# A change to a kernel

A Trainium2 kernel in Tile. Each change is traced through the code before it is run; then its result is given, and at the end why.

## The inputs

From the reference program:

~~~python
D_MODEL = 2048
BATCH = 1
SEQ = 512
DEPTH = 1
DEC_BATCH = 8
DEC_SEQ = 16
PAST_LEN = 512
CHUNK = 64
Q_BLOCK = 128
A_HEADS = 8
A_DK = 64
A_DV = 2 * A_DK
A_WIDTH = A_HEADS * A_DV
B_HEAD = 64
B_WIDTH = D_MODEL - A_WIDTH
B_HEADS = B_WIDTH // B_HEAD
W_RANK = 64
A_RANK = 64
G_RANK = 128
RW_COLS = 3 * B_WIDTH + W_RANK + A_RANK + G_RANK
RW_SPLITS = [B_WIDTH, 2 * B_WIDTH, 3 * B_WIDTH, 3 * B_WIDTH + W_RANK, 3 * B_WIDTH + W_RANK + A_RANK]
IN_COLS = 3 * A_WIDTH + RW_COLS
D_FF = 5632
FFN_CONV = 3
EPS = 1e-6
GN_EPS = 64e-5
kernel_name = 'hymba_diffattn_rwkv7_convffn_stream'
_first_inputs = setup_inputs
_narrow_inputs = setup_inputs
~~~

The reference program's inputs, by name, type and shape:

~~~text
x_prompt: float32 [1, 512, 2048]
x_sample: float32 [8, 16, 2048]
c_prompt: float32 [1, 2048]
c_sample: float32 [8, 2048]
cache_k: float32 [1, 8, 512, 8, 128]
cache_v: float32 [1, 8, 512, 8, 128]
state_wkv: float32 [1, 8, 16, 64, 64]
state_shift: float32 [1, 8, 3328]
state_ffn_conv: float32 [1, 8, 2, 11264]
w_ada: float32 [1, 2048, 12288]
b_ada: float32 [1, 12288]
g_pre_mix: float32 [1, 2048]
g_post_mix: float32 [1, 2048]
g_pre_ffn: float32 [1, 2048]
g_post_ffn: float32 [1, 2048]
w_in: float32 [1, 2048, 6400]
lam_q1: float32 [1, 64]
lam_k1: float32 [1, 64]
lam_q2: float32 [1, 64]
lam_k2: float32 [1, 64]
g_subln: float32 [1, 128]
mu_shift: float32 [1, 3328]
w0: float32 [1, 1024]
w_w2: float32 [1, 64, 1024]
a0: float32 [1, 1024]
w_a2: float32 [1, 64, 1024]
w_g2: float32 [1, 128, 1024]
k_k: float32 [1, 1024]
k_a: float32 [1, 1024]
r_k: float32 [1, 16, 64]
ln_x_w: float32 [1, 1024]
ln_x_b: float32 [1, 1024]
w_out: float32 [1, 2048, 2048]
w_up: float32 [1, 2048, 11264]
w_conv_ffn: float32 [1, 3, 11264]
w_down: float32 [1, 5632, 2048]
~~~

## The kernel

This version passes the check below. Parts that the changes do not touch are left out, as marked.

~~~python
import math
from contextlib import ExitStack
import concourse.bass as bass
import concourse.tile as tile
from concourse import mybir
from concourse._compat import with_exitstack
F32 = mybir.dt.float32
F16 = mybir.dt.float16
I32 = mybir.dt.int32
AF = mybir.ActivationFunctionType
ALU = mybir.AluOpType
AX = mybir.AxisListType
P = 128
D = 2048
KD = 16
TP = 512
NS = 8
TS = 16
T = TP + NS * TS
HN = ((0, 384), (384, 640))
HF = ((320, 640), (0, 320))
HL = ((256, 640), (0, 256))
DFF = 5632
NPAIR = DFF // P
SECS = (6, 6, 6, 6, 6, 4, 4, 6)
HT = T // 2
NPE = 3
NP0 = 1
WS = 2
WO = 2
WH = 4
YI = 5
RING = 4
NE = 2
EPS = 1e-6
GN_EPS = 64e-5
SW = 64.0
SH = 16.0
INV = 1.0 / (SW * SH)
XG = 2
NKW = 10
PF = ((), (1, 3, 5), (1, 3, 5))
PQ = ((3, 6), (), range(8), range(8), range(0, 8, 2))
PA = (0, 2, 4, 6)
YP = (range(0, KD, 2), (0, 2, 5, 7, 10, 12, 15))
W0 = (16.0, 20.0)
IW = (3.5, 4.0, 3.5, 3.5)
TCX = dict(schedule_with_timeline_sim=True)
LAM_INIT = 0.8 - 0.6 * math.exp(-0.3 * 0)
C_DEC = math.exp(-0.5)
V_BADA = 0
V_GPM = 96
V_GPO = 112
V_GPF = 128
V_GPOF = 144
V_MU = 160
V_W0 = 186
V_A0 = 194
V_KK = 202
V_KA = 210
V_RK = 218
V_LNW = 226
V_LNB = 234
V_GSUB = 242
NV = V_GSUB + 1
C_BONE = 0
C_MP = 128
C_MS = 192
C_SM = 256
C_NEG = 258
C_LM = 514
C_E16 = 516
NC = 532
C_ST = NC
C_DP = 0
C_DS = 64
C_SEL = 144
NST = 153
C_ID = NC + NST
# ... lines 80 to 89 left out
    same = s[:, None] // 16 == t[None, :] // 16
# ... lines 91 to 109 left out
class Interleave:
    SLACK = (0.4, 0.4, 0.4, 0.4)
    class Task:
        def __init__(self, gen, prio, t):
            self.gen, self.prio, self.t, self.want, self.held, self.send = gen, prio, t, None, [], None
    def __init__(self):
        self.on = False
        self.clk = 0.0
        self.busy = {"A": [], "V": [], "P": []}
        self.eng = {"A": 0.0, "V": 0.0, "P": 0.0}
        self.cur = None
        self.tasks = []
        self.mk = None
        self.busy_pump = False
    def start(self, banks):
        self.on = True
        self.free_at = {b: 0.0 for b in banks}
        self.pinned = set()
    def off(self):
        self.on = False
    def pe(self, cost):
        self.clk += cost
        if self.cur:
            self.cur.t = self.clk + 0.2
    def op(self, e, cost):
        s = max(self.cur.t if self.cur else 0.0, self.clk)
        q = self.busy[e] = [z for z in self.busy[e] if z[1] > self.clk]
        for b0, b1 in q:
            if s + cost <= b0:
                break
            s = max(s, b1)
        q.append((s, s + cost))
        q.sort()
        self.eng[e] = q[-1][1]
        if self.cur:
            self.cur.t = s + cost + 0.12
    def wait(self, us):
        if self.cur:
            self.cur.t = max(self.cur.t, self.clk) + us
    def spawn(self, gen, prio, t=None):
        if t is None:
            t = self.cur.t if self.cur else self.clk
        self.tasks.append(self.Task(gen, prio, t))
        self.tasks.sort(key=lambda z: z.prio)
    def take(self):
        b = min((b for b in self.free_at if b not in self.pinned), key=lambda b: self.free_at[b])
        self.pinned.add(b)
        return b
    def unpin(self, b):
        self.pinned.discard(b)
        self.free_at[b] = self.cur.t if self.cur else self.clk
    def ready(self, z, now):
        w = z.want
        if callable(w):
            return w()
        slack = self.SLACK[z.prio]
        if z.t + slack > now:
            return False
        n = w[1] if isinstance(w, tuple) else (w or 0)
        return n <= sum(1 for b, t in self.free_at.items() if b not in self.pinned and t + slack <= now)
# ... lines 170 to 191 left out
    def pump(self):
        if not self.on or self.cur:
            return
        go = True
        while go:
            go = False
            for z in list(self.tasks):
                if self.ready(z, self.clk):
                    self.resume(z)
                    go = True
                    break
    def step(self):
        assert self.tasks
        self.pump()
        self.clk += 0.1
    def drain(self, cond):
        while not cond():
            self.step()
@with_exitstack
def layer_kernel(ctx: ExitStack, tc: tile.TileContext, xT, cT, vecs, consts, lamv, wada1, wada2,
# ... lines 212 to 215 left out
    def nm(s):
        uid[0] += 1
        return f"{s}_{uid[0]}"
    S = Interleave()
    MUL, ADD, SUB = ALU.mult, ALU.add, ALU.subtract
    def free(o):
        n = 1
        for d in o.shape[1:]:
            n *= d
        return n
    def mm(out, lhsT, rhs, start, stop):
        nc.tensor.matmul(out, lhsT, rhs, start=start, stop=stop, skip_group_check=True)
        n = free(out)
        if rhs.dtype == F16:
            S.pe(n / 2400 + 0.002)
        else:
            m = out.shape[0]
            S.pe(max(64, n) * 4 / 2400 / (4 if m <= 32 else 2 if m <= 64 else 1) + 0.005)
    def act(out, in_, func, scale=1.0, bias=0.0, accum=None):
        if accum is None:
            nc.scalar.activation(out, in_, func, scale=scale, bias=bias)
        else:
            nc.scalar.activation(out, in_, func, scale=scale, bias=bias, accum_out=accum)
        S.op("A", free(out) * 0.838e-3 + 0.09)
        if S.cur:
            S.cur.t += 0.13
    def tt(out, a, b, op):
        nc.vector.tensor_tensor(out, a, b, op)
        S.op("V", free(out) * 1.04e-3 + 0.07)
    def pt(out, a, b, op):
        nc.gpsimd.tensor_tensor(out, a, b, op)
        S.op("P", free(out) * 2.16e-3 + 0.13)
    def ts(out, a, s1, s2=None, op0=ALU.mult, op1=None):
        if op1 is None:
            nc.vector.tensor_scalar(out, a, s1, None, op0)
        else:
            nc.vector.tensor_scalar(out, a, s1, s2, op0, op1)
        S.op("V", free(out) * 0.55e-3 + 0.07)
    def stt(out, a, s, b, op0, op1):
        nc.vector.scalar_tensor_tensor(out, a, s, b, op0, op1)
        S.op("V", free(out) * 1.04e-3 + 0.07)
    def cpy(out, a, psum=False):
        nc.vector.tensor_copy(out, a)
        S.op("V", free(out) * (1.04e-3 if psum else 0.55e-3) + 0.07)
    def rec(out, a):
        nc.vector.reciprocal(out, a)
        S.op("V", free(out) * 6.5e-3 + 0.07)
    def rmax(out, a):
        nc.vector.reduce_max(out, a, axis=AX.X)
        S.op("V", free(a) * 1.04e-3 + 0.07)
    def rsum(out, a):
        nc.vector.reduce_sum(out, a, axis=AX.X)
        S.op("V", free(a) * 1.04e-3 + 0.07)
    def tp(out, a):
        nc.vector.transpose(out=out, in_=a)
        S.op("V", free(out) * 1.04e-3 + 0.07)
    cp = ctx.enter_context(tc.tile_pool(name="cp", bufs=1))
    dr = ctx.enter_context(tc.tile_pool(name="dr", bufs=1, space=bass.MemoryType.DRAM))
    pp = ctx.enter_context(tc.tile_pool(name="pp", bufs=1, space=bass.MemoryType.PSUM))
    wp = ctx.enter_context(tc.tile_pool(name="wp", bufs=1))
    ap_ = ctx.enter_context(tc.tile_pool(name="ap", bufs=1))
    def bank(i):
        return pp.tile([P, 512], F32, tag=f"b{i}", name=nm("ps"))
    S.mk = bank
    class Rot:
        def __init__(self, ids):
            self.ids, self.i = ids, 0
        def __call__(self):
            b = bank(self.ids[self.i % len(self.ids)])
            self.i += 1
            return b
    ident = cp.tile([P, P], F32, name="ident")
    ones = cp.tile([P, 1], F32, name="ones")
    ggm = cp.tile([P, KD, 9], F32, name="ggm")
    gsf = cp.tile([P, KD, 9], F32, name="gsf")
    shf = cp.tile([P, KD, 9], F32, name="shf")
    ggf = cp.tile([P, KD, 9], F32, name="ggf")
    mxd = [dr.tile([P, 2, T], F16, name=f"mxd{i}") for i in range(KD)]
    x1d = dr.tile([P, KD, T], F32, name="x1d")
    def split(hl, st, n, sw=SW):
        act(hl[:, 0, :n], st[:, :n], AF.Copy, scale=sw)
        stt(hl[:, 1, :n], st[:, :n], sw, hl[:, 0, :n], MUL, SUB)
    wpools, whpools = [(wp, "ws", WS)], [(wp, WH)]
    def wtile():
        uid[1] += 1
        pool, tag, bufs = wpools[uid[1] % len(wpools)]
        return pool.tile([P, 1024], F32, tag=tag, bufs=bufs, name=nm("ws"))
    def whtile():
        uid[2] += 1
        pool, bufs = whpools[uid[2] % len(whpools)]
        return pool.tile([P, 2, 1024], F16, tag="wh", bufs=bufs, name=nm("wh"))
    def unit(src, n):
        st = wtile()
        nc.sync.dma_start(st[:, :n], src)
        hl = whtile()
        split(hl, st, n)
        return hl
    def gstep(ps, it, rhs, n0, n1, first, last):
        hl, kk, k = it
        n = n1 - n0
        wh_, wl_ = hl[:, 0, kk * P:(kk + 1) * P], hl[:, 1, kk * P:(kk + 1) * P]
        rh, rl = rhs(k, 0, n0, n1), rhs(k, 1, n0, n1)
        mm(ps[:, :n], wh_, rh, first, False)
        mm(ps[:, :n], wh_, rl, False, False)
        mm(ps[:, :n], wl_, rh, False, last)
    def gemm(ps, order, rhs, n0, n1):
        for i, it in enumerate(order):
            gstep(ps, it, rhs, n0, n1, i == 0, i == len(order) - 1)
            S.pump()
    def rsqrt(out, src, pool, tag):
        shp = list(src.shape)
        y = pool.tile(shp, F32, tag=tag + "y", name=nm("rsy"))
        t = pool.tile(shp, F32, tag=tag + "t", name=nm("rst"))
        hx = pool.tile(shp, F32, tag=tag + "h", name=nm("rsh"))
        ts(t.bitcast(I32), src.bitcast(I32), 1, None, ALU.arith_shift_right)
        ts(y.bitcast(I32), t.bitcast(I32), -1, 0x5F3759DF, MUL, ADD)
        ts(hx, src, -0.5)
        for it in range(3):
            tt(t, y, y, MUL)
            tt(t, t, hx, MUL)
            stt(out if it == 2 else y, t, 1.5, y, ADD, MUL)
    def split_act(hl, src, n0, n1):
        act(hl[:, 0, n0:n1], src, AF.Copy)
        tt(hl[:, 1, n0:n1], src, hl[:, 0, n0:n1], SUB)
    def sv(ap2):
        return ap2.rearrange("p (s t) -> p s t", t=TS)
    def sb(v):
        return v.unsqueeze(2).broadcast_to([P, NS, TS])
    hT = ap_.tile([P, KD, 2, T], F16, tag="A", name="hT")
    def rh_h(k, part, n0, n1):
        return hT[:, k, part, n0:n1]
    START = (49, 48, 24, 32, 40)
    mix_pool = ctx.enter_context(ExitStack())
    mc = mix_pool.enter_context(tc.tile_pool(name="mc", bufs=1))
    cst = mc.tile([P, NC], F32, name="cst")
    vec = mc.tile([P, NV], F32, name="vec")
    cta = mc.tile([P, KD, 32], F32, name="cta")
    ssh = mc.tile([P, 26, NS], F32, name="ssh")
    sho = mc.tile([P, 26, 9], F32, name="sho")
    w0h = mc.tile([P, 8], F32, name="w0h")
    a0h = mc.tile([P, 8], F32, name="a0h")
    nkk_v = mc.tile([P, 8], F32, name="nkk_v")
    ka2 = mc.tile([P, 8], F32, name="ka2")
    kb2 = mc.tile([P, 8], F32, name="kb2")
    gsub = mc.tile([P, 1], F32, name="gsub")
    lam = mc.tile([P, 1], F32, name="lam")
    dpl = mc.tile([P, 64], F32, name="dpl")
    dsl = mc.tile([P, 80], F32, name="dsl")
    lpa = mix_pool.enter_context(tc.tile_pool(name="lpa", bufs=1))
    def ext_tile():
        return lpa.tile([P, 1 + TP + NS * (TS + 1)], F32, tag="ext", bufs=3, name=nm("ext"))
    def ext_s(e):
        return e[:, 1 + TP:].rearrange("p (s t) -> p s t", t=TS + 1)
    def ext_mix(pool, e, idx, tag, x=None):
        es = ext_s(e)
        if x is None:
            x = pool.tile([P, T], F32, tag=tag, name=nm(tag))
# ... lines 373 to 389 left out
    with ExitStack() as sx:
        sp = sx.enter_context(tc.tile_pool(name="sp", bufs=1))
        cin = sp.tile([P, KD, 9], F32, name="cin")
        cs0 = sp.tile([P, NST], F32, name="cs0")
        gsm = sp.tile([P, KD, 9], F32, name="gsm")
        shm = sp.tile([P, KD, 9], F32, name="shm")
        lam_in = sp.tile([P, 4, 64], F32, name="lam_in")
        xg = [sp.tile([P, XG, T], F32, name=f"x_{j}") for j in range(KD // XG)]
# ... lines 398 to 401 left out
        nc.scalar.dma_start(vec, vecs)
        nc.scalar.dma_start(ident, consts[:, C_ID:C_ID + P])
        nc.scalar.dma_start(cst, consts[:, 0:NC])
        nc.scalar.dma_start(cs0, consts[:, C_ST:C_ST + NST])
        nc.scalar.dma_start(lam_in, lamv)
        nc.scalar.dma_start(ssh, sshT)
        nc.vector.memset(ones, 1.0)
        nc.gpsimd.memset(cta, 0.0)
        cth = sp.tile([P, KD, 9], F32, name="cth")
        act(cth, cin, AF.Tanh, scale=0.5)
        ts(cth, cth, 0.5, 0.5, MUL, ADD)
        tt(cta[:, :, 0:9], cth, cin, MUL)
        acc = sp.tile([P, T], F32, name="sqs")
        for j in range(KD):
            sq = acc if j == 0 else sp.tile([P, T], F32, tag="sq", bufs=3, name=nm("sq"))
# ... lines 417 to 422 left out
        ms = sp.tile([P, 5], F32, name="ms")
        rs = sp.tile([P, 5], F32, name="rs")
        ts(ms, stb[:, 0:5], 1.0 / D, EPS, MUL, ADD)
        rsqrt(rs, ms, sp, "rq")
        rb = sp.tile([P, T], F32, name="rb")
        for n0, n1 in HN:
# ... lines 429 to 432 left out
        b1 = sp.tile([P, KD], F32, name="b1")
        g16 = sp.tile([P, KD], F32, name="g16")
# ... lines 435 to 443 left out
        def modulation(j):
            ab = abs_[:, 256 * (j % 2):256 * (j % 2) + 256]
            for a in range(4):
                w = sp.tile([P, 1024], F32, tag="wa", bufs=8, name=nm("wa"))
# ... lines 448 to 451 left out
            asb = sp.tile([P, 256], F32, tag="asb", bufs=2, name=nm("asb"))
# ... lines 453 to 458 left out
        def modulated(j):
            xn = sp.tile([P, T], F32, tag="xn", bufs=2, name=nm("xn"))
            tt(xn, xs[j], rb, MUL)
            hf = sp.tile([P, T], F32, tag="hf", bufs=2, name=nm("hf"))
            act(hf[:, 0:TP], xn[:, 0:TP], AF.Identity, scale=gsm[:, j, 0:1], bias=shm[:, j, 0:1])
            tt(sv(hf[:, TP:T]), sv(xn[:, TP:T]), sb(gsm[:, j, 1:9]), MUL)
            tt(sv(hf[:, TP:T]), sv(hf[:, TP:T]), sb(shm[:, j, 1:9]), ADD)
            split_act(hT[:, j], hf, 0, T)
        def units_of(u):
            for cis in (START[0:2], START[2:4], START[4:5]):
                st, n = wtile(), 512 * len(cis)
                for i, ci in enumerate(cis):
                    nc.sync.dma_start(st[:, 512 * i:512 * i + 512], winT[ci, :, u * 512:u * 512 + 512])
                hl = whtile() if n == 1024 else sp.tile([P, 2, 512], F16, tag="wq", bufs=2, name=nm("wq"))
                split(hl, st, n)
                for i, ci in enumerate(cis):
                    units0[u, ci] = (hl, 4 * i)
# ... lines 476 to 479 left out
        for j in range(KD):
            if j + 2 < KD:
                modulation(j + 2)
            if j + 1 < KD:
                modulated(j + 1)
            if j % 4 == 0 and j < 12:
                units_of(j // 4 + 1)
            for n, ci in enumerate(START):
# ... lines 488 to 490 left out
                for r in range(2):
                    o = pbank[ci][:, 0:TP] if r == 0 else sbank[ci]
                    n0, n1 = (0, TP) if r == 0 else (TP, T)
                    first = j == 0 and (r == 0 or n == 0)
                    mm(o, wh_, rh_h(j, 0, n0, n1), first, False)
                    mm(o, wh_, rh_h(j, 1, n0, n1), False, False)
# ... lines 497 to 503 left out
        lpr = sp.tile([P, 2, 64], F32, name="lpr")
        lsm = sp.tile([P, 2], F32, name="lsm")
        tt(lpr, lam_in[:, 0:4:2, :], lam_in[:, 1:4:2, :], MUL)
        nc.vector.reduce_sum(lsm, lpr, axis=AX.X)
        act(lsm, lsm, AF.Exp)
        stt(lam, lsm[:, 0:1], LAM_INIT, lsm[:, 1:2], ADD, SUB)
        lco = sp.tile([P, 2], F32, name="lco")
        lam1 = sp.tile([P, 1], F32, name="lam1")
        ts(lam1, lam, -1.0, -1.0, MUL, ADD)
        for j in range(2):
            stt(lco[:, j:j + 1], cst[:, C_LM + j:C_LM + j + 1], lam1, ones[:, 0:1], MUL, ADD)
        ts(dpl, cs0[:, C_DP:C_DP + 64], lco[:, 0:1])
        ts(dsl, cs0[:, C_DS:C_DS + 80], lco[:, 1:2])
        sg = lpa.tile([P, 2, T], F16, name="SG")
        tw = lpa.tile([P, 2, T], F16, name="TW")
        def parts_of(hl, x):
            act(hl[:, 0], x, AF.Copy, scale=SH)
            stt(hl[:, 1], x, SH, hl[:, 0], MUL, SUB)
        for ci in START:
# ... lines 523 to 531 left out
            elif ci == 48:
                x = ext_mix(sp, e, ci - 24, "x48")
                act(x[0:64, :], x[0:64, :], AF.Tanh)
                hl = sp.tile([P, 2, T], F16, name="twhl")
# ... lines 536 to 541 left out
    lp = mix_pool.enter_context(tc.tile_pool(name="lp", bufs=1, reuse_waits="tile"))
# ... lines 543 to 546 left out
    fl = set()
    def in_chunk(ci, evac):
        us = [unit(winT[ci, :, u * 1024:(u + 1) * 1024], 1024) for u in range(2)]
        order = [(us[k // 8], k % 8, k) for k in range(KD)]
        for h, (n0, n1) in enumerate(HN):
            ps = gb()
            gemm(ps, order, rh_h, n0, n1)
            evac(h, n0, n1, ps)
    def rw_in(ci):
        e = ext_tile()
        def ev(h, n0, n1, ps):
            if h == 0:
                act(e[:, 1:385], ps[:, 0:384], AF.Copy, scale=INV)
            else:
                act(e[:, 385:513], ps[:, 0:128], AF.Copy, scale=INV)
                act(ext_s(e)[:, :, 1:TS + 1], sv(ps[:, 128:256]), AF.Copy, scale=INV)
        in_chunk(ci, ev)
        return e
    HS = (slice(0, 64), slice(64, 128))
    QH = tuple(slice(32 * q, 32 * q + 32) for q in range(4))
    HB = (slice(0, 32), slice(64, 96))
    HK = (slice(32, 64), slice(96, 128))
    HB16 = (slice(0, 16), slice(64, 80))
    NB = 10
    wrow = lp.tile([P, 20], F32, name="wrow")
    nc.vector.memset(wrow, 1.0)
    zer = lp.tile([P, T], F32, tag="pts", name="zer")
    nc.vector.memset(zer, 0.0)
    tds = [dr.tile([2 * NB, 32, 2, 32], F32, name=f"td{i}") for i in range(3)]
# ... lines 576 to 580 left out
    def on_halves(pst, fn):
        for (n0, n1), ps in zip(HN, pst):
            fn(ps[:, :n1 - n0], n0, n1)
    mt_, direct = [], set()
    def mixed(k, n0, n1, src, tile_):
        if mt_:
            direct.add((k, n0))
            split_act(mt_[0][:, k], src, n0, n1)
        else:
            hl = tile_().rearrange("p (u t) -> p u t", u=2)
            split_act(hl, src, 0, n1 - n0)
            nc.gpsimd.dma_start(mxd[k][:, :, n0:n1], hl)
    class Seg:
        def __init__(self):
            self.AR = lp.tile([P, NB, 64], F32, tag="AR", bufs=3, name=nm("AR"))
            self.GB = lp.tile([P, NB, 128], F32, tag="GB", bufs=3, name=nm("GB"))
            self.VT = lp.tile([P, NB, 64], F32, tag="VT", bufs=3, name=nm("VT"))
    def rwkv(c, er, ek, ev):
        if c:
            yield lambda: ("rest", c - 1, 1) in fl
        bk = lp.tile([P, 20, 2, 32], F32, tag="bk", name=nm("bk"))
# ... lines 602 to 609 left out
        lw = lp.tile([P, 3, P], F32, tag="t2", name=nm("lw"))
        nc.sync.dma_start(lw, lora[c])
        L0 = lp.tile([P, T], F32, tag="L0", name=nm("L0"))
        L1 = lp.tile([P, T], F32, tag="L1", name=nm("L1"))
        th = bk[:, :, 0, :]
        nk = lp.tile([P, T], F32, tag="nk", name=nm("nk"))
        t2 = lp.tile([P, T], F32, tag="t2", name=nm("t2"))
        dcol = lp.tile([P, 24], F32, tag="dcol", bufs=2, name=nm("dcol"))
        bo = lp.tile([P, T], F32, tag="bo", bufs=2, name=nm("bo"))
        S.wait(3.0 if c else W0[1])
        wl = lp.tile([P, 3, P], F16, tag="lora", name=nm("lora"))
        wg = lp.tile([P, 2, P], F16, tag="lorg", bufs=2, name=nm("lorg"))
# ... lines 622 to 626 left out
        def lora_mm(ps, z, n0, n1):
            mm(ps, wl[:, z], tw[:, z, n0:n1], True, False)
            mm(ps, wl[HS[z], 2], tw[HS[z], z, n0:n1], False, True)
# ... lines 630 to 646 left out
        act(Dc, L1, AF.Exp, scale=-0.5 * C_DEC)
        act(Rc, L1, AF.Exp, scale=0.5 * C_DEC)
# ... lines 649 to 651 left out
        sq = lp.tile([P, T], F32, tag="t2", name=nm("sq"))
# ... lines 653 to 657 left out
        nrm = lp.tile([P, 5, 2], F32, tag="nrm", name=nm("nrm"))
# ... lines 659 to 662 left out
        act(v32(t2), th, AF.Identity, scale=ka2[:, c:c + 1], bias=kb2[:, c:c + 1])
# ... lines 664 to 669 left out
        def bonus():
            pst = yield 2
            on_halves(pst, lambda ps, n0, n1: mm(ps, cst[:, C_BONE:C_BONE + P], t2[:, n0:n1], True, True))
            on_halves(pst, lambda ps, n0, n1: tt(bo[:, n0:n1], xv[:, n0:n1], ps, MUL))
            fl.add(("bonus", c))
        S.spawn(bonus(), 1)
        S.spawn(chain(c, wg, dcol, bo), 0)
        for s in range(2):
# ... lines 678 to 681 left out
            AR, GB, VT = sg_.AR, sg_.GB, sg_.VT
# ... lines 683 to 693 left out
            BT = bk[:, NB * s:NB * s + NB]
            tt(BT, BT, v32(Rc[:, tk]).unsqueeze(2).broadcast_to([P, NB, 2, 32]), MUL)
            BT = BT.rearrange("p b u t -> p b (u t)")
# ... lines 697 to 705 left out
            gd = dr.tile([2 * NB, 32, 32], F32, tag="gd", bufs=3, name=nm("gd"))
# ... lines 707 to 738 left out
    def inverse(c, s, gd):
        GB, VT = segs[c, s].GB, segs[c, s].VT
        td = tds[(2 * c + s) % 3]
        S.wait(IW[0])
        yield 0
        if c or s:
            yield lambda: ("inv", 2 * c + s - 1) in fl
        AU = lp.tile([4 * NB, 16, 16], F32, tag="AU", name=nm("AU"))
        TU = lp.tile([4 * NB, 2, 16, 16], F32, tag="TU", name=nm("TU"))
# ... lines 748 to 750 left out
        X = TU[:, 0]
        tuf = TU.rearrange("p u t j -> p (u t j)")
        nc.gpsimd.memset(tuf, 0.0)
        nc.gpsimd.memset(tuf[:, 0:256:17], 1.0)
        S.wait(IW[1])
        yield 0
        for k in range(15):
            n, m = 15 - k, k + 1
            tm = lp.tile([4 * NB, 64], F32, tag="fs", name=nm("fs"))
# ... lines 760 to 770 left out
        fl.add(("inv", 2 * c + s))
        S.wait(IW[2])
        yield 0
        for h in range(2):
            nc.sync.dma_start(VT[HB[h]], td[NB * h:NB * h + NB].rearrange("b t u j -> t b (u j)"))
        S.wait(IW[3])
        yield 0
        ps, = yield 1
        UT = lp.tile([P, NB, 16], F32, tag="UT", name=nm("UT"))
# ... lines 780 to 801 left out
    def first(sg_, i, pc, rhs_s, rhs_v, start):
        for h in range(2):
            mm(pc[HS[h]], sg_.AR[HS[h], i, :], rhs_s(h), start, False)
        for h in range(2):
            mm(pc[HB[h]], sg_.GB[HK[h], i, 0:32], rhs_v(h), False, True)
    def streams(c, dcol):
        sn = lp.tile([P, NS, 64], F32, tag="sn", name=nm("sn"))
# ... lines 809 to 811 left out
        GB, VT = sg_.GB, sg_.VT
        XV = lp.tile([P, 4, 2, 64], F32, tag="t3", name=nm("XVs"))
# ... lines 814 to 820 left out
        for h in range(2):
            nc.gpsimd.tensor_tensor(XV[HK[h]], vrep[HK[h]], m4[HK[h]], MUL)
            tt(XV[HB[h]], pc[HB[h]], m4[HB[h]], MUL)
        S.wait(1.0)
        yield 0
        for q in range(4):
# ... lines 827 to 834 left out
        tm = lp.tile([P, 4, 64], F32, tag="ytm", name=nm("ytm"))
# ... lines 836 to 842 left out
    def chain(c, wg, dcol, bo):
# ... lines 844 to 846 left out
        St = lp.tile([P, 64], F32, tag="S", bufs=3, name=nm("S"))
        nc.gpsimd.memset(St, 0.0)
        yield lambda: ("seg", c, 0) in fl
        for b in range(16):
# ... lines 851 to 860 left out
            GB, VT = sg_.GB, sg_.VT
# ... lines 862 to 871 left out
            S2 = lp.tile([P, 64], F32, tag="S", bufs=3, name=nm("S"))
# ... lines 873 to 878 left out
            if b % 8 == 7:
                if b == 7:
                    if c:
                        yield lambda: ("gn", c - 1) in fl
                    ytks[c] = ytk = lp.tile([P, 10, 64], F32, tag="ytk", name=nm("ytk"))
# ... lines 884 to 901 left out
        sq = lp.tile([P, T], F32, tag="t3", name=nm("sqy")).rearrange("p (b v) -> p b v", v=64)
        vs = lp.tile([P, 10], F32, tag="vs", name=nm("vs"))
        vr = lp.tile([P, 10], F32, tag="vr", name=nm("vr"))
# ... lines 905 to 914 left out
        ys = lp.tile([P, T], F32, tag="ys", name=nm("ys"))
# ... lines 916 to 920 left out
        act(ys, ys, AF.Identity, scale=vec[:, V_LNW + c:V_LNW + c + 1], bias=vec[:, V_LNB + c:V_LNB + c + 1])
        tt(ys, ys, bo, ADD)
        pst = yield 2
        def gate_mm(ps, n0, n1):
            mm(ps, wg[:, 0], sg[:, 0, n0:n1], True, False)
            mm(ps, wg[:, 0], sg[:, 1, n0:n1], False, False)
            mm(ps, wg[:, 1], sg[:, 0, n0:n1], False, True)
# ... lines 928 to 930 left out
        mixed(8 + c, 0, T, ys, lambda: lp.tile([P, T], F32, tag="t3", name=nm("hl")).bitcast(F16))
        fl.add(("out", c))
    qbd = [lp.tile([P, NS, 32], F32, name=f"qbd{i}") for i in range(2)]
    for z in qbd:
        nc.vector.memset(z, 0.0)
    def softmax(s_ps, n, pt, D_out, dmask, extra):
        mx = lp.tile([P, 2], F32, tag="mx", bufs=3, name=nm("mx"))
        sm = lp.tile([P, 2], F32, tag="sm", bufs=3, name=nm("sm"))
        rmax(mx[:, 0:1], s_ps)
        if extra is not None:
            rmax(mx[:, 1:2], extra)
            tt(mx[:, 0:1], mx[:, 0:1], mx[:, 1:2], ALU.max)
        ts(mx[:, 0:1], mx[:, 0:1], -0.125)
        act(pt[:, 0:n], s_ps, AF.Exp, scale=0.125, bias=mx[:, 0:1], accum=sm[:, 0:1])
        if extra is not None:
            act(pt[:, n:n + P], extra, AF.Exp, scale=0.125, bias=mx[:, 0:1], accum=sm[:, 1:2])
            tt(sm[:, 0:1], sm[:, 0:1], sm[:, 1:2], ADD)
        rec(sm[:, 0:1], sm[:, 0:1])
        ts(D_out, dmask, sm[:, 0:1])
        S.wait(1.1)
    def sub_norm(osb, n, tag):
        ssq = lp.tile([P, n], F32, tag="ssq" + tag, name=nm("ssq"))
        rr = lp.tile([P, n], F32, tag="rr" + tag, name=nm("rr"))
        for i in range(n):
            jk = lp.tile([P, P], F32, tag="jk", name=nm("jk"))
            act(jk, osb[:, i, :], AF.Square, accum=ssq[:, i:i + 1])
        ts(ssq, ssq, 1.0 / P, EPS, MUL, ADD)
        rsqrt(rr, ssq, lp, "aq" + tag)
        dgs = []
        for i in range(n):
            dg = lp.tile([P, P], F32, tag="dga" + tag, bufs=2, name=nm("dga"))
            ts(dg, ident, rr[:, i:i + 1])
            dgs.append(dg)
        S.wait(0.7)
        return dgs
    ring_src = [src for h in range(8) for g in range(2)
                for src in [ckT[h, 4 * g + i] for i in range(4)] + [cvN[h, g, k] for k in range(4)]]
    ring = []
    def ring_fill(n):
        if n < len(ring_src):
            z = lp.tile([P, 512], F32, tag="ckv", bufs=RING, name=nm("ckv"))
            src = ring_src[n]
            nc.sync.dma_start(z if len(src.shape) == 2 else z.rearrange("p (i d) -> p i d", d=P), src)
            ring.append((z, max(S.clk, S.cur.t if S.cur else 0.0) + 4.0))
    for n in range(RING):
        ring_fill(n)
    def attn_streams(h, qb, kT, vtk):
        osb = lp.tile([P, 2, P], F32, tag="osbs", name=nm("osbs"))
        for g in range(2):
            n0 = 16 * h + 8 * g
            spi, = yield ("pin", 1)
            sps = bank(spi)
            for i in range(4):
                while S.cur.t < ring[n0 + i][1]:
                    S.cur.t = ring[n0 + i][1]
                    yield 0
                mm(sps[32 * i:32 * i + 32, :], qb[:, 4 * g + i, :], ring[n0 + i][0], True, True)
                ring_fill(n0 + i + RING)
            sp2, = yield 1
            for i in range(4):
                mm(sp2[32 * i:32 * i + 32, 0:P], qb[:, 4 * g + i, :], kT[:, TP:T], True, True)
            nw = lp.tile([P, P], F32, tag="nw", name=nm("nw"))
            tt(nw, sp2[:, 0:P], cst[:, C_NEG + g * P:C_NEG + (g + 1) * P], ADD)
            pt = lp.tile([P, T], F32, tag="pts", name=nm("pts"))
            Dm = lp.tile([P, 80], F32, tag="Dms", name=nm("Dms"))
            softmax(sps, 512, pt, Dm, dsl, nw)
            S.unpin(spi)
            aps, = yield 1
            for k in range(5):
                mm(aps[:, k * 80:k * 80 + 80], pt[:, k * P:(k + 1) * P], Dm, True, True)
            aT = lp.tile([P, 5, 80], F32, tag="aTs", name=nm("aTs"))
            act(aT, aps[:, 0:400].rearrange("p (k q) -> p k q", q=80), AF.Copy)
            opi, = yield ("pin", 1)
            ops = bank(opi)
            for k in range(4):
                while S.cur.t < ring[n0 + 4 + k][1]:
                    S.cur.t = ring[n0 + 4 + k][1]
                    yield 0
                cvt = ring[n0 + 4 + k][0].rearrange("p (i d) -> p i d", d=P)
                for i in range(4):
                    mm(ops[32 * i:32 * i + 32, 0:P], aT[:, k, 16 * i:16 * i + 32], cvt[:, i, :], k == 0, False)
                ring_fill(n0 + 4 + k + RING)
            for i in range(4):
                mm(ops[32 * i:32 * i + 32, 0:P], aT[:, 4, 16 * i:16 * i + 32], vtk[:, 4, :], False, True)
            act(osb[:, g, :], ops[:, 0:P], AF.Copy)
            S.unpin(opi)
        dgs = sub_norm(osb, 2, "s")
        tp, = yield 1
        for i in range(2):
            mm(tp[:, i * P:(i + 1) * P], osb[:, i, :], dgs[i], True, True)
        om = lp.tile([P, NS * TS], F32, tag="oms", name=nm("oms"))
        act(sv(om), tp[:, 0:256].rearrange("p (s t) -> p s t", t=32)[:, :, 0:16], AF.Copy, scale=gsub[:, 0:1])
        mixed(h, TP, T, om, lambda: lp.tile([P, 2 * NS * TS], F16, tag="hls", name=nm("hls")))
        fl.add(("as", h))
    def attn_prompt(h, g, osb, qT, kT, vtk):
        for q in range(g, 8, 2):
            n = 64 * (q + 1)
            sps, = yield 1
            for m in range(2):
                mm(sps[HS[m], 0:n], qT[HS[m], 64 * q:64 * q + 64], kT[HS[m], 0:n], True, True)
            pt = lp.tile([P, 512], F32, tag=f"ptp{g}", name=nm("ptp"))
            Dm = lp.tile([P, 64], F32, tag=f"Dmp{g}", name=nm("Dmp"))
            softmax(sps[:, 0:n], n, pt, Dm, dpl, None)
            aps, = yield 1
            nkt = (n + 127) // P
            for k in range(nkt):
                kw = min(P, n - k * P)
                mm(aps[0:kw, k * 64:k * 64 + 64], pt[:, k * P:k * P + kw], Dm, True, True)
            aT = lp.tile([P, 4, 64], F32, tag=f"aTp{g}", name=nm("aTp"))
            full = n // P
            if full:
                cpy(aT[:, 0:full, :], aps[:, 0:full * 64].rearrange("p (k q) -> p k q", q=64), psum=True)
            if full < nkt:
                cpy(aT[0:64, full, :], aps[0:64, full * 64:full * 64 + 64], psum=True)
            r = HS[q % 2]
            ops, = yield 1
            for k in range(nkt):
                kw = min(P, n - k * P)
                mm(ops[r, 0:P], aT[0:kw, k, :], vtk[0:kw, k, :], k == 0, k == nkt - 1)
            act(osb[r, q // 2, :], ops[r, 0:P], AF.Copy)
        fl.add(("apq", h, g))
    def attn_prompt_end(h, osb):
        yield lambda: ("apq", h, 0) in fl and ("apq", h, 1) in fl
        om = ext_tile() if h == ALT else lp.tile([P, T], F32, tag="vT", name=nm("om"))
        for i0 in (0, 2):
            dgs = sub_norm(osb[:, i0:i0 + 2, :], 2, "p")
            tp, = yield 1
            for i in range(2):
                mm(tp[:, i * P:(i + 1) * P], osb[:, i0 + i, :], dgs[i], True, True)
            act(om[:, i0 * P:(i0 + 2) * P], tp[:, 0:256], AF.Copy, scale=gsub[:, 0:1])
        mixed(h, 0, TP, om[:, 0:TP], lambda: lp.tile([P, TP], F32, tag="ptp0", name=nm("hlp")).bitcast(F16))
        fl.add(("ap", h))
    attended = lambda h: ("as", h) in fl and ("ap", h) in fl
    ALT = 6
    def attention(h, qb, qT, kT, vT):
        if h:
            yield lambda: attended(h - 1)
        vtk = lp.tile([P, 5, P], F32, tag="vtk", name=nm("vtk"))
        for i0, i1 in ((0, 4), (4, 5)):
            ps, = yield 1
            for i in range(i0, i1):
                mm(ps[:, (i - i0) * P:(i - i0 + 1) * P], vT[:, i * P:(i + 1) * P], ident, True, True)
            act(vtk[:, i0:i1, :], ps[:, 0:(i1 - i0) * P].rearrange("p (i d) -> p i d", d=P), AF.Copy)
        osb = lp.tile([P, 4, P], F32, tag="osbp", name=nm("osbp"))
        for g in range(2):
            S.spawn(attn_prompt(h, g, osb, qT, kT, vtk), 2)
        S.spawn(attn_prompt_end(h, osb), 2)
        S.spawn(attn_streams(h, qb, kT, vtk), 2)
        yield 0
    def attn_in(h):
        qb = qbd[h == ALT]
        if h == ALT:
            vT, kT, qT = (ext_tile()[:, 0:n] for n in (T, T, TP))
        else:
            qT = lp.tile([P, TP], F32, tag="qT", name=nm("qT"))
            kT = lp.tile([P, T], F32, tag="kT", name=nm("kT"))
            vT = lp.tile([P, T], F32, tag="vT", name=nm("vT"))
        def ev_q(hf, n0, n1, ps):
            if hf == 0:
                act(qT[:, 0:384], ps[:, 0:384], AF.Copy, scale=INV)
            else:
                act(qT[:, 384:512], ps[:, 0:128], AF.Copy, scale=INV)
                for m in range(2):
                    act(qb[HS[m], :, 16 * m:16 * m + 16], sv(ps[HS[m], 128:256]), AF.Copy, scale=INV)
        def ev_to(dst):
            def f(hf, n0, n1, ps):
                act(dst[:, n0:n1], ps[:, :n1 - n0], AF.Copy, scale=INV)
            return f
        in_chunk(16 + h, ev_to(vT))
        in_chunk(8 + h, ev_to(kT))
        in_chunk(h, ev_q)
        nc.gpsimd.dma_start(kTo[h], kT)
        nc.gpsimd.dma_start(vTo[h], vT)
        S.spawn(attention(h, qb, qT, kT, vT), 2)
    comps = [(0, ggm, V_GPO, "gt"), (1, shf, 0, "sh"), (2, gsf, V_GPF, "sc"), (3, ggf, V_GPOF, "gt")]
    def ada():
        S.wait(W0[0])
        yield 0
        for i, out, g_off, kind in comps:
            acc = lp.tile([P, 512], F32, tag="acc", name=nm("acc"))
            for k in range(KD):
                ws = []
                for u in range(2):
                    w = lp.tile([P, 1024], F32, tag="wa", bufs=2, name=nm("wa"))
                    nc.sync.dma_start(w, wada2[i, k, u])
                    ws.append(w)
                S.wait(6.0)
                ab, = yield 1
                for u in range(2):
# ... lines 1120 to 1122 left out
                if k == 0:
                    cpy(acc, ab, psum=True)
                else:
                    tt(acc, acc, ab, ADD)
                S.wait(3.0)
                yield 0
            tp, = yield 1
            for s in range(4):
                mm(tp[:, s * P:(s + 1) * P], acc[:, s * P:(s + 1) * P], ident, True, True)
            src = tp.rearrange("p (s g i) -> p g s i", s=4, g=4)[:, :, :, 0:9]
            bb = vec[:, V_BADA + 16 * (i + 2):V_BADA + 16 * (i + 3)].rearrange("p (g s) -> p g s", s=4)
# ... lines 1134 to 1158 left out
    mt = ap_.tile([P, KD, 2, T], F16, tag="A", name="mt")
    mt_.append(mt)
    there = [k for k in range(KD) if ("out", k - 8) in fl or ("as", k) in fl and ("ap", k) in fl]
    KORD = there + [k for k in range(KD) if k not in there]
    NT = len(there)
    def rh_m(k, part, n0, n1):
        return mt[:, k, part, n0:n1]
    def out_units(j):
        us = [unit(woutT[j, :, u * 1024:(u + 1) * 1024], 1024) for u in range(2)]
        return [(us[k // 8], k % 8, k) for k in KORD]
    for n0, n1 in HF:
# ... lines 1170 to 1173 left out
        for n0, n1 in z:
            nc.sync.dma_start(mt[:, k, :, n0:n1], mxd[k][:, :, n0:n1])
    early = {}
    orders = [out_units(j) for j in range(NE)]
# ... lines 1178 to 1191 left out
    hp = ctx.enter_context(tc.tile_pool(name="hp", bufs=1, reuse_waits="tile"))
    FB = hp.tile([P, 7, 8, 2, HT], F16, tag="B", name="FB")
    op_pool = ctx.enter_context(ExitStack())
    op = op_pool.enter_context(tc.tile_pool(name="op", bufs=1, reuse_waits="tile"))
    mo = op.tile([P, KD, T], F32, name="mo")
    wpools += [(op, "ws", WO)] * (WO // 2)
    class SumSq:
        def __init__(self, pool, tags=(("qa", 4), ("sq", 2), ("rbt", 2)), n=HT):
            self.pool, self.acc, self.tags, self.ps, self.n, self.nb = pool, None, tags, None, n, n // 64
        def tile(self, i):
            tag, bufs = self.tags[i]
            return self.pool.tile([P, self.n], F32, tag=tag, bufs=bufs, name=nm("sq"))
        def add(self, src):
            first = self.acc is None
            sq = self.tile(0 if first else 1)
            act(sq, src, AF.Square)
            if first:
                self.acc = sq
            else:
                nc.gpsimd.tensor_tensor(self.acc, self.acc, sq, ADD)
        def sum(self, ps, more=()):
            self.ps = ps
            z = [self.acc, *more]
            for n, sq in enumerate(z):
                for i in range(self.nb):
                    mm(ps[0:64, i:i + 1], sq[:, 64 * i:64 * i + 64], ones[:, 0:1], n == i == 0, n == len(z) - 1)
        def rstd(self, ps=None):
            if self.ps is None:
                self.sum(ps)
            rs = self.pool.tile([64, self.nb], F32, tag="rs", bufs=2, name=nm("rs"))
            ms = self.pool.tile([64, self.nb], F32, tag="ms", bufs=2, name=nm("ms"))
            ts(ms, self.ps[0:64, 0:self.nb], 1.0 / D, EPS, MUL, ADD)
            rsqrt(rs, ms, self.pool, "nq")
            return rs
        def rows(self, ps, rs):
            for i in range(self.nb):
                mm(ps[:, 64 * i:64 * i + 64], rs[:, i:i + 1].broadcast_to([64, P]), ident[0:64, 0:64], True, True)
            rb = self.tile(2)
            act(rb, ps[:, :self.n], AF.Copy)
            return rb
    def gate_add(out, src, res, gg, n0, n1):
        p1 = min(n1, TP) - n0
        stt(out[:, 0:p1], src[:, 0:p1], gg[:, 0:1], res[:, 0:p1], MUL, ADD)
        if n1 > TP:
            tt(sv(src[:, p1:n1 - n0]), sv(src[:, p1:n1 - n0]), sb(gg[:, 1:9]), MUL)
            tt(out[:, p1:n1 - n0], src[:, p1:n1 - n0], res[:, p1:n1 - n0], ADD)
    def split_neg(hi, lo, src):
        act(hi, src, AF.Copy, scale=-1.0)
        stt(lo, src, -1.0, hi, MUL, SUB)
    def form(i, k, src, pool=False):
        if i in (2, 5):
            split_neg(FB[:, i, k, 0], FB[:, i, k, 1], src)
        elif pool:
            act(FB[:, i, k, 0], src, AF.Copy)
            pt(FB[:, i, k, 1], src, FB[:, i, k, 0], SUB)
        else:
            split_act(FB[:, i, k], src, 0, HT)
    def post_mix(hf, sums):
        n0, n1 = HF[hf]
        xts = []
        def xload(j):
            xts.append(op.tile([P, HT], F32, tag="xt", bufs=8, name=nm("xt")))
            nc.sync.dma_start(xts[-1], xT[:, j, n0:n1])
        for j in range(6):
            xload(j)
        S.wait(2.0)
        yield 0
        ps, = yield 1
# ... lines 1260 to 1263 left out
        sums = SumSq(op)
        for j in range(KD):
# ... lines 1266 to 1275 left out
            if j % 2:
                yield 0
        S.wait(0.0 if hf else 2.0)
        yield 0
        ps, = yield 1
# ... lines 1281 to 1285 left out
            def on(i, k):
                return pt if k in PQ[i] else tt
            def h2(i, k, m, j):
                on(i, k)(m, m, rb, MUL)
                act(m, m, AF.Identity, scale=gsf[:, j, 0:1], bias=shf[:, j, 0:1])
# ... lines 1291 to 1343 left out
        S.cur.t = max(S.eng["A"], S.eng["V"])
        yield 0
        fl.add(("h2", 0))
    def parts(k):
        (a0, a1), (b0, b1) = HF
        return mo[:, k, a0:a1], mo[:, k, b0:b1], mo[:, 8 + k, b0:b1]
    sums = [SumSq(op) for _ in HF]
    def out_done(j, hf, ps):
        n0, n1 = HF[hf]
        act(mo[:, j, n0:n1], ps[:, :HT], AF.Copy, scale=INV)
        sums[hf].add(mo[:, j, n0:n1])
    for hf, (n0, n1) in enumerate(HF):
# ... lines 1356 to 1364 left out
    for hf, (n0, n1) in enumerate(HF):
# ... lines 1366 to 1373 left out
        S.spawn(post_mix(hf, sums[hf]), 1, S.eng["A"])
    def product(ps, hl, i, first, last):
        for k in range(8):
            gstep(ps, (hl, k, k), lambda k, part, n0, n1: FB[:, i, k, part, :], 0, HT, first and k == 0, last and k == 7)
            S.pump()
    def wload(ci, u):
        st = wtile()
        nc.sync.dma_start(st, wupT[ci, :, u * 1024:(u + 1) * 1024])
        return st
    def wsplit(st, sw=SW):
        hl = whtile()
        split(hl, st, 1024, sw)
        return hl
    ea = ap_.tile([P, NPE + NP0, 4, HT], F32, tag="A", name="ea")
# ... lines 1388 to 1392 left out
    def ahead_unit():
        ci, u, sw = loads.pop(0)
        hls.append(wsplit(wload(ci, u), sw))
    def next_unit():
        if loads:
            ahead_unit()
        return hls.pop(0)
# ... lines 1400 to 1425 left out
    fp = ctx.enter_context(tc.tile_pool(name="fp", bufs=1, reuse_waits="tile"))
    whpools[:] = [(wp, WH)] * WH + [(fp, 5 - WH)] * (5 - WH)
    cwv = fp.tile([P, 264], F32, name="cwv")
    nc.sync.dma_start(cwv, cwT)
    EW = 2 + TP + NS * (TS + 2)
    ZW = EW - 2
    fb = Rot(range(8))
    PS = TP - HT
# ... lines 1434 to 1436 left out
    def stage(t, n):
        pool, tag, bufs = wtags[t]
        return pool.tile([P, 1024], F32, tag=tag, bufs=bufs, name=nm("ws"))[:, 0:n]
    def wstage(t, src):
        st = stage(t, src.shape[1])
        nc.sync.dma_start(st, src)
        return st
    def half(t):
        return fp.tile([P, HT], F32, tag=t, bufs=2 if t == "p0" else 1, name=nm(t))
    class Weights:
        def __init__(self, w11, w12, w21, w22, s):
            self.w11, self.w12, self.w21, self.w22, self.s = w11, w12, w21, w22, s
            self.n = w11.shape[1]
# ... lines 1450 to 1463 left out
        banks = {}
# ... lines 1465 to 1477 left out
    OUP = ((2, 3), (0, 0), (1, 4), (0, 1), (1, 5), (2, 2), (1, 6))
    ODN = ((2, 3), (0, 0), (1, 4), (0, 1), (3, 5), (3, 2), (2, 6))
    def up_pair(m, e1, e2):
        def to_first(fn, e):
            fn(e[:, 2 + HT:2 + TP], slice(0, PS), lambda z: z)
            fn(e[:, 2 + TP:].rearrange("p (s t) -> p s t", t=TS + 2)[:, :, 2:TS + 2], slice(PS, HT), sv)
# ... lines 1484 to 1512 left out
    def down_weights(j, m0, n):
        h = n // 2 * P
        st1 = wstage(("w11", "w12")[j % 2], wdnT[j, :, m0 * P:(m0 + n) * P])
        st2 = wstage("w22", wdnT[8 + j, :, m0 * P:(m0 + n) * P])
        return Weights(st1[:, 0:h], st1[:, h:], st2[:, 0:h], st2[:, h:], stage("s" if j % 2 else "w21", h))
    def down_pair(j, w, forms, first, last, prep):
        prods = seven(w, lambda i, k, part: forms[k][:, i, part, :], ODN)
        (a0, a1), (b0, b1) = HF
        f11, f21, f12, f22 = f[:, j, a0:a1], f[:, 8 + j, a0:a1], f[:, j, b0:b1], f[:, 8 + j, b0:b1]
        def add(o, first=False, by=INV):
            if first:
                act(o, next(prods)[:, :HT], AF.Copy, scale=by)
            else:
                stt(o, next(prods)[:, :HT], by, o, MUL, ADD)
        add(f22, first)
        add(f22, by=-INV)
# ... lines 1529 to 1538 left out
        def first_parts(z):
            zs = z[:, TP + 2:TP + 2 + NS * (TS + 2)].rearrange("p (s t) -> p s t", t=TS + 2)[:, :, 0:TS]
            return (z[:, HT:TP], slice(0, PS), lambda o: o), (zs, slice(PS, HT), sv)
        def whole(i, x):
            act(fm[:, i, 0], x, AF.Copy)
            tt(fm[:, i, 1], x, fm[:, i, 0], SUB)
        def pieces(i, z):
            for x, r, v in first_parts(z):
                act(v(fm[:, i, 0, r]), x, AF.Copy)
                tt(v(fm[:, i, 1, r]), x, v(fm[:, i, 0, r]), SUB)
# ... lines 1549 to 1566 left out
    def section(si):
        m0, n = sum(SECS[:si]), SECS[si]
        hist = fp.tile([P, 2, 6, 2 * NS], F32, tag="hist", bufs=1, name=nm("hist"))
        last2 = fp.tile([P, 2, 6, 2 * (NS + 1)], F32, tag="last2", bufs=1, name=nm("last2"))
        for gv in range(2):
            nc.sync.dma_start(hist[:, gv, 0:n, :], chist[:, 44 * gv + m0:44 * gv + m0 + n, :])
        return m0, n, hist, last2
    def gated(sec, m):
        m0, n, hist, last2 = sec
        es2 = []
        for gv in range(2):
            e = fp.tile([P, EW], F32, tag="fe", bufs=3, name=nm("fe"))
# ... lines 1579 to 1584 left out
        for gv, e in enumerate(es2):
# ... lines 1586 to 1589 left out
            zt = fp.tile([P, EW], F32, tag="z", bufs=3, name=nm("z"))
# ... lines 1591 to 1605 left out
    for si, npair in enumerate(SECS):
        acts = []
        m0 = sec[0]
        for i in range(npair):
# ... lines 1610 to 1612 left out
            if si == len(SECS) - 1:
                zz = z[0][:, TP + 2:].rearrange("p (s t) -> p s t", t=TS + 2)[:, :, 0:TS]
                if m % 2 == 0:
                    ah2 = fp.tile([P, 2, 2, T], F16, tag="act", bufs=3, name=nm("act"))
# ... lines 1617 to 1622 left out
            if i % 2 == 0:
                fm = fp.tile([P, 7, 2, HT], F16, tag="act", bufs=3, name=nm("act"))
# ... lines 1625 to 1645 left out
        if f is None:
            f = ap_.tile([P, KD, T], F32, tag="A", name="f")
        if si < len(SECS) - 1:
            ws = [down_weights(j, m0, npair) for j in range(2)]
            def prep(j):
                if j + 2 < KD // 2:
                    ws.append(down_weights(j + 2, m0, npair))
            for j in range(KD // 2):
                down_pair(j, ws[j], acts, si == 0, si == len(SECS) - 2, lambda: prep(j))
        else:
            x1t = hp.tile([P, KD * T + NKW * npair * P], F32, tag="B", name="x1")
# ... lines 1657 to 1660 left out
            def y_out(h, j):
                n0, n1 = HL[h]
                fj = f[:, j, n0:n1]
                tt(fj, fj, rb, MUL)
                (pt if j in YP[h] else tt)(fj, fj, x1[:, j, n0:n1], ADD)
                nc.sync.dma_start(yT[:, j, n0:n1], fj)
            for h, (n0, n1) in enumerate(HL):
                sq = SumSq(fp, (("fe", 3), ("z", 3), ("rbt", 1)), n1 - n0)
                for j in range(KD):
# ... lines 1670 to 1676 left out
                    else:
                        last = fp.tile([P, n1 - n0], F32, tag="p0", bufs=2, name=nm("sql"))
# ... lines 1679 to 1727 left out
_OUTS = [("yT", (P, KD, T)), ("kTo", (8, P, T)), ("vTo", (8, P, T)), ("wkvp", (8, P, 64)),
# ... lines 1729 to 1745 left out
def kernel(**inputs):
# ... lines 1747 to 1754 left out
    for name, a in lay.items():
        arrays[f"in_{name}"] = a
        args.append(nc.dram_tensor(f"in_{name}", a.shape, _mybir.dt.from_np(a.dtype), kind="ExternalInput").ap())
    for name, shape in _OUTS:
        args.append(nc.dram_tensor(f"out_{name}", shape, _mybir.dt.float32, kind="ExternalOutput").ap())
# ... lines 1760 to 1764 left out
~~~

## The check

Each version is built for the chip and then run in the instruction-level simulator with its race detector on. The run must end, and the outputs must be finite and agree with the reference within bounds. A version can fail by a data race, a semaphore race, a deadlock, NaN or inf, wrong values, a read of memory that it has not written, or a refusal by the build. The simulator fills memory that was never written with NaN and refuses most reads of bytes that still belong to an earlier tile. Tile gives a tile its slot at its first write; tiles of one tag take their slots in the order in which the code first writes them, while other ready work may be reordered; a deadlock over slots is found when the kernel is built.

## Change 1, to the kernel above

~~~diff
--- before.py
+++ after.py
@@ -359,7 +359,7 @@
     kb2 = mc.tile([P, 8], F32, name="kb2")
     gsub = mc.tile([P, 1], F32, name="gsub")
     lam = mc.tile([P, 1], F32, name="lam")
-    dpl = mc.tile([P, 64], F32, name="dpl")
+    nlam = mc.tile([P, 1], F32, name="nlam")
     dsl = mc.tile([P, 80], F32, name="dsl")
     lpa = mix_pool.enter_context(tc.tile_pool(name="lpa", bufs=1))
     def ext_tile():
@@ -510,9 +510,8 @@
         lco = sp.tile([P, 2], F32, name="lco")
         lam1 = sp.tile([P, 1], F32, name="lam1")
         ts(lam1, lam, -1.0, -1.0, MUL, ADD)
-        for j in range(2):
-            stt(lco[:, j:j + 1], cst[:, C_LM + j:C_LM + j + 1], lam1, ones[:, 0:1], MUL, ADD)
-        ts(dpl, cs0[:, C_DP:C_DP + 64], lco[:, 0:1])
+        stt(lco[:, 1:2], cst[:, C_LM + 1:C_LM + 2], lam1, ones[:, 0:1], MUL, ADD)
+        ts(nlam, lam, -1.0)
         ts(dsl, cs0[:, C_DS:C_DS + 80], lco[:, 1:2])
         sg = lpa.tile([P, 2, T], F16, name="SG")
         tw = lpa.tile([P, 2, T], F16, name="TW")
@@ -1022,35 +1021,61 @@
         act(sv(om), tp[:, 0:256].rearrange("p (s t) -> p s t", t=32)[:, :, 0:16], AF.Copy, scale=gsub[:, 0:1])
         mixed(h, TP, T, om, lambda: lp.tile([P, 2 * NS * TS], F16, tag="hls", name=nm("hls")))
         fl.add(("as", h))
-    def attn_prompt(h, g, osb, qT, kT, vtk):
-        for q in range(g, 8, 2):
-            n = 64 * (q + 1)
-            sps, = yield 1
+    neg = lp.tile([P, 64], F32, name="neg")
+    nc.vector.memset(neg, -1e30)
+    def attn_prompt(h, osb, qT, kT, vtk):
+        NQ = TP // P
+        def scores(j, banks):
+            n = P * (j + 1)
+            s = [banks[0][:, 0:n], banks[-1][:, 512 - n:512]]
+            for u in range(2):
+                for m in range(2):
+                    r = u ^ m
+                    o, n1 = P * j + 64 * r, n - 64 * (1 - r)
+                    mm(s[m][HS[r], 0:n1], qT[HS[m], o:o + 64], kT[HS[m], 0:n1], True, True)
+                    if r == 0:
+                        mm(s[m][HS[0], n1:n], ident[HS[m], HS[m]], neg[HS[m], :], True, True)
+            return s
+        def soft(j, s):
+            n = P * (j + 1)
+            mx = lp.tile([P, 2], F32, tag="mx", bufs=3, name=nm("mx"))
+            sm = lp.tile([P, 2], F32, tag="sm", bufs=3, name=nm("sm"))
+            rr = lp.tile([P, 3], F32, tag="rsp", bufs=2, name=nm("rsp"))
+            pts = []
             for m in range(2):
-                mm(sps[HS[m], 0:n], qT[HS[m], 64 * q:64 * q + 64], kT[HS[m], 0:n], True, True)
-            pt = lp.tile([P, 512], F32, tag=f"ptp{g}", name=nm("ptp"))
-            Dm = lp.tile([P, 64], F32, tag=f"Dmp{g}", name=nm("Dmp"))
-            softmax(sps[:, 0:n], n, pt, Dm, dpl, None)
-            aps, = yield 1
-            nkt = (n + 127) // P
-            for k in range(nkt):
-                kw = min(P, n - k * P)
-                mm(aps[0:kw, k * 64:k * 64 + 64], pt[:, k * P:k * P + kw], Dm, True, True)
-            aT = lp.tile([P, 4, 64], F32, tag=f"aTp{g}", name=nm("aTp"))
-            full = n // P
-            if full:
-                cpy(aT[:, 0:full, :], aps[:, 0:full * 64].rearrange("p (k q) -> p k q", q=64), psum=True)
-            if full < nkt:
-                cpy(aT[0:64, full, :], aps[0:64, full * 64:full * 64 + 64], psum=True)
-            r = HS[q % 2]
-            ops, = yield 1
-            for k in range(nkt):
-                kw = min(P, n - k * P)
-                mm(ops[r, 0:P], aT[0:kw, k, :], vtk[0:kw, k, :], k == 0, k == nkt - 1)
-            act(osb[r, q // 2, :], ops[r, 0:P], AF.Copy)
-        fl.add(("apq", h, g))
+                rmax(mx[:, m:m + 1], s[m])
+                ts(mx[:, m:m + 1], mx[:, m:m + 1], -0.125)
+                pt = lp.tile([P, 512], F32, tag=f"ptp{m}", name=nm("ptp"))
+                act(pt[:, 0:n], s[m], AF.Exp, scale=0.125, bias=mx[:, m:m + 1], accum=sm[:, m:m + 1])
+                pts.append(pt[:, 0:n])
+            rec(rr[:, 0:2], sm)
+            stt(rr[:, 2:3], sm[:, 0:1], nlam, rr[:, 1:2], MUL, MUL)
+            stt(pts[0], pts[1], rr[:, 2:3], pts[0], MUL, ADD)
+            S.wait(1.1)
+            return pts[0], rr
+        def values(j, ops, aT, rr):
+            for k in range(j + 1):
+                mm(ops, aT[:, k, :], vtk[:, k, :], k == 0, k == j)
+            act(osb[:, j, :], ops, AF.Copy, scale=rr[:, 0:1])
+        s = scores(0, (yield 1))
+        last = None
+        for j in range(NQ):
+            pt, rr = soft(j, s)
+            b, *sb_ = yield (2, 3, 3, 2)[j]
+            if last is not None:
+                values(j - 1, b[:, 384:512] if j < 3 else sb_[0][:, 0:P], *last)
+            for k in range(j + 1):
+                mm(b[:, k * P:(k + 1) * P], pt[:, k * P:(k + 1) * P], ident, True, True)
+            aT = lp.tile([P, NQ, P], F32, tag="aTp", name=nm("aTp"))
+            act(aT[:, 0:j + 1, :], b[:, 0:(j + 1) * P].rearrange("p (k q) -> p k q", q=P), AF.Copy)
+            last = aT, rr
+            if j + 1 < NQ:
+                s = scores(j + 1, sb_)
+        ops, = yield 1
+        values(NQ - 1, ops[:, 0:P], *last)
+        fl.add(("apq", h))
     def attn_prompt_end(h, osb):
-        yield lambda: ("apq", h, 0) in fl and ("apq", h, 1) in fl
+        yield lambda: ("apq", h) in fl
         om = ext_tile() if h == ALT else lp.tile([P, T], F32, tag="vT", name=nm("om"))
         for i0 in (0, 2):
             dgs = sub_norm(osb[:, i0:i0 + 2, :], 2, "p")
@@ -1072,8 +1097,7 @@
                 mm(ps[:, (i - i0) * P:(i - i0 + 1) * P], vT[:, i * P:(i + 1) * P], ident, True, True)
             act(vtk[:, i0:i1, :], ps[:, 0:(i1 - i0) * P].rearrange("p (i d) -> p i d", d=P), AF.Copy)
         osb = lp.tile([P, 4, P], F32, tag="osbp", name=nm("osbp"))
-        for g in range(2):
-            S.spawn(attn_prompt(h, g, osb, qT, kT, vtk), 2)
+        S.spawn(attn_prompt(h, osb, qT, kT, vtk), 2)
         S.spawn(attn_prompt_end(h, osb), 2)
         S.spawn(attn_streams(h, qb, kT, vtk), 2)
         yield 0
~~~

### Trace

1. Hunks in order.
- `dpl` [P,64] in `mc` is replaced by `nlam` [P,1].
- `lco[:, 0:1]` and the `dpl` write are dropped; `ts(nlam, lam, -1.0)` is added; `dsl` still reads `lco[:, 1:2]`.
- `attn_prompt` is rewritten as one task per head: new tile `neg` [P,64], tags `mx`, `sm`, `rsp`, `ptp0`, `ptp1`, `aTp` [P,4,128]; banks come from `yield 1`, `yield (2, 3, 3, 2)[j]`, `yield 1`.
- `attn_prompt_end` waits on `("apq", h)`.
- `attention` spawns one `attn_prompt` instead of two.

2. Small names. `lco[:, 1:2]` is written by the new `stt` before `ts(dsl, ...)` reads it; column 0 has no printed reader left. `nlam` is written from `lam` in the start block and first read in `soft`. `neg` is filled by `nc.vector.memset(neg, -1e30)` before the first `scores`. The flag `("apq", h)` is added and awaited under one spelling.

3. Bank map of the loop.
- Before the loop: `scores(0, (yield 1))` gets one bank X, so `banks[0]` and `banks[-1]` are the same tile. n = 128: `s[0]` = X[:, 0:128], `s[1]` = X[:, 384:512].
- j = 0: two banks, `b` and one in `sb_`. `scores(1, sb_)`: n = 256, `s[0]` = Y[:, 0:256], `s[1]` = Y[:, 256:512], again one bank.
- j = 1, 2: three banks; `scores(2)` (n = 384) and `scores(3)` (n = 512) put `s[0]` and `s[1]` in separate banks.
- j = 3: `b` takes four transposes over 0:512, `values(2, ...)` writes `sb_[0][:, 0:P]`.
The column ranges are disjoint wherever a bank is shared.

4. Coverage inside `scores(0)`, n = 128, in issue order.
- u0 m0: r = 0, o = 0, n1 = 64. X[0:64, 0:64] from `qT[0:64, 0:64]`, `kT[0:64, 0:64]`. Then the mask, X[0:64, 64:128], from `ident[0:64, 0:64]`, `neg[0:64]`.
- u0 m1: r = 1, o = 64, n1 = 128. X[64:128, 384:512] from `qT[64:128, 64:128]`.
- u1 m0: r = 1. X[64:128, 0:128] from `qT[0:64, 64:128]`.
- u1 m1: r = 0. X[0:64, 384:448] from `qT[64:128, 0:64]`, then the mask X[0:64, 448:512] from `ident[64:128, 64:128]`.
Every element of both `s[m]` is written before `rmax` reads it. Each matmul has `start` and `stop` set, and a first matmul clears bits but not data, so earlier outputs in the bank survive. For j = 3, r = 0: o = 384, n1 = 448, mask 448:512, inside `qT` (512) and the bank.

5. Do two row tiles write one bank and quadrant together? The operands `HS[m]` start at partition 0 or 64, so m selects the row tile and r the output quadrants. The Trainium skill, page "PSUM — Partial Sum Buffer", states that different row tiles must not write the same bank at the same time, that software has to synchronise them, and that two such writes of one tiling mode into one bank × quadrant raise the collision error. The Trainium skill, page "TensorE: Matmul & The Clock Gate", states that matmuls start and end in program order but that those on different row groups overlap, starting a few nanoseconds apart.
In X the sequence of (row tile, output partitions) is: (0, 0:64), (0, 0:64), (1, 64:128), (0, 64:128), (1, 0:64), (1, 0:64).
- Second to third: row tile changes and the quadrants differ, as in the old line `mm(sps[HS[m], 0:n], qT[HS[m], ...` where row tile and output half moved together.
- Third to fourth: u0 m1 writes X[64:128, 384:512] from row tile 1; the next instruction, u1 m0, writes X[64:128, 0:128] from row tile 0. Same bank, same quadrants 2 and 3, different row tiles, adjacent in the queue.
- First two against last two: row tile 0 then row tile 1 on X[0:64], two matmuls apart.
`S.pe` only advances a counter in Python and `scores` holds no `yield`, so no instruction comes between them. Tile gives two TensorE instructions queue order only, and the safe form is one PSUM tile per row tile; here both share one tile for j = 0 and j = 1. Start order does not keep the third matmul from still writing when the fourth begins. No line puts a semaphore between them, so this is a bank conflict on the first call for head 0, repeated in Y and for every head. For j = 2 and 3 each row tile has its own bank and the conflict does not arise.

6. Arithmetic of `soft`. With p0, p1 the exponentials and s0, s1 their sums: `rr[:, 0:2]` = 1/s0, 1/s1; `rr[:, 2:3]` = s0·(−λ)/s1; `pts[0]` = p0 − λ(s0/s1)p1. `values` scales by 1/s0 per query partition, giving p0/s0 − λ·p1/s1. The masked entries give exp(−1.25e29) = 0, finite. Queries 128j..128j+63 see 128j+64 keys and the next 64 see 128(j+1), matching the old n = 64(q+1). `osb[:, j, :]` holds the same rows as the old `osb[r, q // 2, :]`. The formula is the differential form.

7. Slots. `rsp` has two slots: trip j writes its `rr` while `values(j-1)` still needs the earlier one, so two are live and two exist. `aTp` has one slot: the new `aT` is first written by the `act` after `values(j - 1)` has issued its matmuls, which do not depend on that `act`. `ptp0` is rewritten in `soft(j+1)` after the transposes of trip j. `mx` and `sm` keep `bufs=3`, as in `softmax`. No cycle appears among these.

8. Bank `b` for j = 1, 2. `values` accumulates in `b[:, 384:512]` and finishes its group before the transposes write 0:256 or 0:384, so no group is open across a `start`. The `act` reading 384:512 and the transposes are different engines in one tile, which Tile serialises by bank. The same holds for `rmax` of `s[1]` against the `act` on `s[0]` in X. These matmuls use all 128 rows.

9. Lifetime of `s` across yields. `scores(j+1)` is followed by `soft(j+1)` with no `yield` between, so all reads are traced before the banks are handed on. How `resume` frees banks is left out. The number of banks given to `S.start` is left out too, so whether three can be free at once is not settled by the printed lines.

10. Space. Removed: `dpl` 256 B, `Dmp0`/`Dmp1` 512 B, `aTp0`/`aTp1` 2048 B. Added: `aTp` 2048 B, `neg` 256 B, `rsp` and `nlam` small. The total does not grow.

11. Weighing. Values, coverage, slots and space close. The fault found is in step 5: adjacent matmuls from row tiles 1 and 0 into quadrants 2 and 3 of one bank, present in the instruction stream on every schedule from `scores(0)` of head 0. A stall over three banks is only possible and rests on unseen lines. The forecast is a PSUM bank conflict reported as a data race.

Verdict before the run: it fails with a data race (chance of passing: 36 in 100).

### Result

The version failed with a data race.

~~~text
PsumBankConflict: PSUM bank conflict (core 0): PE WRITE(ps_235_1979) and the earlier PE WRITE(ps_235_1979) both use PSUM bank 4, partitions 64-95, and nothing orders them: the earlier instruction is PE instruction #1930 and engine PE is only synchronized with PE instructions through #1832. PSUM collision: two Tensor Engine matmuls from different row tiles (stationary operands at SBUF partitions 64 and 0, tiling mode 64x64) write the same PSUM bank quadrant (partitions 64-127 and 64-127) without ordering. The PE array runs different row tiles of one tiling mode concurrently; on trn2 this is NRT error 1004 (PSUM_COLLISION) at 4 or more fp32 columns per matmul and silently wrong sums at 1-2 columns.
Prior Instruction I-1982 :  PE Matmult out=[dt.float32@ps_235_1979_set+33152:[[512, 64], [1, 128]]] in=[dt.float32@kT_178_1495_set+40960:[[640, 64], [1, 128]], dt.float32@qT_177_1494_set+32832:[[512, 64], [1, 64]]] start_tensor_calc=True stop_tensor_calc=True tile_size=(64, 64) tile_position=(64, 64) 
Current Instruction I-1983 :  PE Matmult out=[dt.float32@ps_235_1979_set+32768:[[512, 64], [1, 128]]] in=[dt.float32@kT_178_1495_set:[[640, 64], [1, 128]], dt.float32@qT_177_1494_set+64:[[512, 64], [1, 64]]] start_tensor_calc=True stop_tensor_calc=True tile_size=(64, 64) tile_position=(0, 64) 
~~~

## Trying a fix

Step 5 found this fault: instructions I-1982 and I-1983 are its third and fourth matmuls of `scores(0)`, from partitions 64 and 0 into partitions 64-127 of PSUM bank 4, tile `ps_235_1979`. A repair must give each row tile its own bank for `scores(0)` and also `scores(1)`.

~~~diff
--- before.py
+++ after.py
@@ -1058,9 +1058,9 @@
                 mm(ops, aT[:, k, :], vtk[:, k, :], k == 0, k == j)
             act(osb[:, j, :], ops, AF.Copy, scale=rr[:, 0:1])
-        s = scores(0, (yield 1))
+        s = scores(0, (yield 2))
         last = None
         for j in range(NQ):
             pt, rr = soft(j, s)
-            b, *sb_ = yield (2, 3, 3, 2)[j]
+            b, *sb_ = yield (3, 3, 3, 2)[j]
             if last is not None:
                 values(j - 1, b[:, 384:512] if j < 3 else sb_[0][:, 0:P], *last)
~~~

Every `scores` call now receives two banks, so `s[0]` takes only row tile 0 and `s[1]` only row tile 1, masks included. The failing version was built with requests for three banks, two in a row, so a third request of that size likely finds its banks. The remaining risk is a changed trace order, or a later race or value error that the first message hid. The index arithmetic checked in the trace is untouched, so passing is more likely than not. Chance of passing: 77 in 100.

The patched version passed the check.

The run confirms that the conflict is gone and that three requests for three banks in a row are met. The forecast guessed this. The patched version was not run on a chip. The patch cures the fault. It gives up one more PSUM bank at the first `yield` and at j = 0. "A repair must give each row tile its own bank" is too strong, since a wait between the two writes would also order them.

## Why change 1 failed

The rule, in the Trainium skill's page "PSUM — Partial Sum Buffer": different row tiles of one tiling mode must not write one bank quadrant together, disjoint columns or not, and queue order does not separate them. The old `mm(sps[HS[m], 0:n], qT[HS[m], ...` was safe because row tile and output half moved together. By that page a trn2 chip would raise error 1004 at this width (not run).

The trace in hindsight. Step 5 decided it, with its third-to-fourth pair. The same conflict predicted for `scores(1)` in Y and for X[0:64] was not seen as a failure of its own; the patched version removes both. Step 9 rested on left-out lines (`resume`, the banks given to `S.start`); the patched version asks for three banks at j = 0, 1 and 2 and ends, so three can be had. Its pass with `soft`, `values` and the tags unchanged bears out steps 6 and 7 in the simulator, and steps 4 and 8 except where they speak of both `s[m]` sharing bank X, which the patched version no longer does.

To carry over. When matmuls whose operands start at different SBUF partitions (here 0 and 64) and so lie in different row tiles are packed into one PSUM tile, list row tile and output partitions for each in issue order; two row tiles of one tiling mode on one bank quadrant need separate banks or quadrants, a wait or an explicit drain, even with disjoint columns. Check each trip where `banks[0]` and `banks[-1]` can be the same tile.
